# Two-layer trunk of windowed attention, gated recurrence, memory attention and output gating

A Trainium2 kernel in Tile, and a series of changes to it. Each change is traced through the code, then its result is given.

`Stream.run` walks a list of weight and cache blocks: each is loaded by DMA into a "raw" tile, in most cases split by the scalar and vector engines into a high and a low fp16 half, and handed to a unit function. Most units call `proj`, which sums three matmul passes over sixteen chunks in a PSUM bank of tag "pj", and then write results into resident tiles such as `qhl`, `mqhl` or `xres`. Layer-norm work and much of the attention and recurrence work sits in generators on the deque `side`; `pump` advances the head by one step after each unit, and `drain` empties the deque before the first output projection of a layer. The relative bias takes a detour through DRAM: `spread_bias` writes skewed copies of `l_t` into `l_d`, and `load_bias` reads them back per head pair. Tile derives the waits for data from the order in which the code issues accesses, and gives slots to tiles of one tag in the order of their first writes.

## The inputs

The reference program's inputs, by name, type and shape:

~~~text
x_prompt: float32 [1, 256, 2048]
x_sample: float32 [8, 1, 2048]
cache_mem_k: float32 [2, 8, 256, 4, 128]
cache_mem_v: float32 [2, 8, 256, 4, 128]
cache_swa_k: float32 [1, 8, 128, 4, 64]
cache_swa_v: float32 [1, 8, 128, 4, 64]
state_hgrn: float32 [1, 8, 12, 128, 128]
mem_prompt: float32 [1, 256, 2048]
rel_bias: float32 [32, 24]
swa_w_in: float32 [1, 2048, 4608]
swa_sinks: float32 [1, 24]
hg_w_in: float32 [1, 2048, 7168]
hg_lb_logits: float32 [2, 1536]
hg_norm_w: float32 [1, 1536]
w_mem_k: float32 [2, 2048, 512]
w_mem_v: float32 [2, 2048, 512]
w_out: float32 [2, 2048, 2048]
ln_w: float32 [2, 2048]
ln_b: float32 [2, 2048]
~~~

## The kernel

This version passes the check below. Parts that the changes do not touch are left out, as marked.

~~~python
import math
from collections import deque
from contextlib import ExitStack
import numpy as np
import concourse.bass as bass
import concourse.tile as tile
from concourse import mybir
from concourse._compat import with_exitstack
F32 = mybir.dt.float32
F16 = mybir.dt.float16
I32 = mybir.dt.int32
AF = mybir.ActivationFunctionType
ALU = mybir.AluOpType
AX = mybir.AxisListType
P = 128
NC = 16
TP = 256
TS = 8
T = TP + TS
NQ = 12
LROW = P * 287 + 32
NM = 4
HD = 12
SW = 1024.0
SA = 8.0
SP = 1024.0
CP = 1.0 / (SW * SA)
CSWA = 0.125 / (SA * SA)
CMEM = (128.0 ** -0.5) / (SA * SA)
MASKED = -1.0e30
ALPHA = 4.0 ** 0.25
LN_EPS = 1e-5
RMS_EPS = 1e-6
LEVELS = (1, 2, 4, 8, 16, 32, 64)
NMASK = len(LEVELS) * 64
SM_LB = 0
SM_NORM = SM_LB + 2 * HD
SM_LNW = SM_NORM + HD
SM_LNB = SM_LNW + 2 * NC
SM_SINK = SM_LNB + 2 * NC
SM_N = SM_SINK + 26
class Stream:
    def __init__(self, nc, pool, nraw, nsplit):
        self.nc, self.pool = nc, pool
        self.nraw, self.nsplit = nraw, nsplit
        self.units = []
        self.raw = {}
        self.hl = {}
    def add(self, src, fn, scale=SW, pre=None, split=True):
        self.units.append((src, fn, scale, pre, split))
    def parts(self, i):
        n = 4 if i == 0 else 1
        w = 2048 // n
        return [slice(k * w, (k + 1) * w) for k in range(n)]
    def load(self, i):
        t = self.pool.tile([P, 2048], F32, tag="raw", name=f"raw{i}", bufs=self.nraw)
        for k, s in enumerate(self.parts(i)):
            self.nc.sync.dma_start(t[:, s], self.units[i][0][:, s])
            if i == 0:
                self.after_load(k)
        self.raw[i] = t
    def prep(self, i):
        _, _, scale, pre, split = self.units[i]
        raw = self.raw[i]
        if pre is not None:
            pre(raw)
        if not split:
            self.hl[i] = raw
            return
        hl = self.pool.tile([P, 2, 2048], F16, tag="hl", name=f"hl{i}", bufs=self.nsplit)
        for k, s in enumerate(self.parts(i)):
            if i == 0:
                self.before_split(k)
            self.nc.scalar.activation(hl[:, 0, s], raw[:, s], AF.Copy, scale=scale)
            self.nc.vector.scalar_tensor_tensor(
                hl[:, 1, s], raw[:, s], scale, hl[:, 0, s], op0=ALU.mult, op1=ALU.subtract
            )
        self.hl[i] = hl
    def run(self, pump):
        n = len(self.units)
        loaded = prepped = 0
        free = 0
        def loads():
            nonlocal loaded
            while loaded < n and loaded < free + self.nraw:
                self.load(loaded)
                loaded += 1
        loads()
        for i in range(n):
            while prepped < n and prepped < i + self.nsplit:
                self.prep(prepped)
                if self.units[prepped][4] and free == prepped:
                    free += 1
                prepped += 1
                loads()
            self.units[i][1](self.hl.pop(i))
            del self.raw[i]
            while free < prepped and (free <= i or self.units[free][4]):
                free += 1
            loads()
            pump(i)
@with_exitstack
def trunk_kernel(
    ctx: ExitStack,
    tc: tile.TileContext,
    xT: bass.AP,
    memT: bass.AP,
    w_in0: bass.AP,
    w_in1: bass.AP,
# ... lines 110 to 113 left out
    c_mv: bass.AP,
    c_sk: bass.AP,
    c_sv: bass.AP,
    state: bass.AP,
    small: bass.AP,
# ... lines 119 to 122 left out
    sel_d: bass.AP,
    y_o: bass.AP,
    mk_o: bass.AP,
    mv_o: bass.AP,
# ... lines 127 to 131 left out
    ss_o: bass.AP,
    dbg=None,
):
    nc = tc.nc
    mm = nc.tensor.matmul
    cp = ctx.enter_context(tc.tile_pool(name="cp", bufs=1))
    ps = ctx.enter_context(tc.tile_pool(name="ps", bufs=1, space=bass.MemoryType.PSUM))
    dp = ctx.enter_context(tc.tile_pool(name="dp", bufs=1, space=bass.MemoryType.DRAM))
    def bank(tag, bufs, name):
        return ps.tile([P, 512], F32, tag=tag, name=name, bufs=bufs)
    stream = Stream(nc, cp, 3, 3)
    xres = cp.tile([P, NC, T], F32, name="xres")
    small_t = cp.tile([P, SM_N], F32, name="small_t")
    nc.gpsimd.dma_start(small_t, small)
    ident = cp.tile([P, P], F32, name="ident")
    nc.gpsimd.dma_start(ident, ident_d)
    ident16 = cp.tile([P, P], F16, name="ident16")
    l0 = ExitStack()
    pm = l0.enter_context(tc.tile_pool(name="pm", bufs=1))
    rel_t = pm.tile([33, 24], F32, name="rel_t")
    nc.gpsimd.memset(rel_t[32:33], MASKED)
    nc.gpsimd.dma_start(rel_t[0:32], relb)
    oneh_t = pm.tile([33, 383 + P], F32, name="oneh_t")
    nc.scalar.dma_start(oneh_t, onehot_d)
    sinks_t = small_t[: TS * NQ, SM_SINK + 24 :]
    ones_ln = cp.tile([P, P], F32, name="ones_ln")
    nc.vector.memset(ones_ln, 1.0 / 2048.0)
    ones_rms = cp.tile([P, P], F32, name="ones_rms")
    nc.vector.memset(ones_rms, 1.0 / 128.0)
    eps_rms = cp.tile([P, 1], F32, name="eps_rms")
    nc.vector.memset(eps_rms, RMS_EPS)
    nsink = cp.tile([P, 24], F32, name="nsink")
    nsinks = pm.tile([TS * NQ, 2], F32, name="nsinks")
    lb = cp.tile([P, HD], F32, name="lb")
    hl_lb = cp.tile([P, 3, HD], F32, name="hl_lb")
    lbw = cp.tile([P, 4, HD], F32, name="lbw")
    l_t = pm.tile([24, 383], F32, name="l_t")
    l_d = dp.tile([24, LROW], F32, name="l_d")[:, :]
    bias_s = pm.tile([P, 2, NQ], F32, name="bias_s")
    def small_work():
        nc.vector.tensor_copy(ident16, ident)
        nc.vector.tensor_scalar_mul(nsink, small_t[:, SM_SINK : SM_SINK + 24], -1.0)
        nc.vector.tensor_scalar_mul(nsinks, sinks_t, -1.0)
        lg = small_t[:, SM_LB : SM_LB + 2 * HD].rearrange("p (l h) -> p l h", l=2)
        nc.vector.tensor_tensor(lbw[:, 0], lg[:, 0], lg[:, 1], op=ALU.max)
        for l in range(2):
            nc.vector.tensor_tensor(lbw[:, 1 + l], lg[:, l], lbw[:, 0], op=ALU.subtract)
        nc.scalar.activation(lbw[:, 1:3], lbw[:, 1:3], AF.Exp)
        nc.vector.tensor_tensor(lbw[:, 3], lbw[:, 1], lbw[:, 2], op=ALU.add)
        nc.vector.reciprocal(lbw[:, 0], lbw[:, 3])
        nc.vector.tensor_tensor(lbw[:, 1], lbw[:, 1], lbw[:, 0], op=ALU.mult)
        nc.vector.tensor_tensor(lbw[:, 2], lbw[:, 2], lbw[:, 0], op=ALU.mult)
        nc.vector.tensor_tensor(lbw[:, 3], lbw[:, 1], lbw[:, 2], op=ALU.add)
        nc.vector.tensor_tensor(lb, lbw[:, 3], lbw[:, 1], op=ALU.subtract)
        nc.vector.tensor_scalar(hl_lb[:, 0], lb, -0.5, 0.5, op0=ALU.mult, op1=ALU.add)
        nc.vector.tensor_scalar(hl_lb[:, 1], lb, 0.5, -0.5, op0=ALU.mult, op1=ALU.add)
        nc.vector.tensor_tensor(hl_lb[:, 2], lb, hl_lb[:, 0], op=ALU.add)
        lps = bank("sc", 2, "lps")
        mm(lps[:24, :383], rel_t, oneh_t[:, :383], start=True, stop=True)
        nc.vector.tensor_copy(l_t, lps[:24, :383])
        bps = bank("sc", 2, "bps")
        mm(bps[:, :24], oneh_t[:32, 383:], rel_t[:32], start=True, stop=True)
        nc.vector.tensor_copy(bias_s, bps[:, :24].rearrange("p (j a) -> p a j", a=2))
    def split_from(dst_hi, dst_lo, src, scale):
        nc.scalar.activation(dst_hi, src, AF.Copy, scale=scale)
        nc.vector.scalar_tensor_tensor(dst_lo, src, scale, dst_hi, op0=ALU.mult, op1=ALU.subtract)
    xhl = cp.tile([P, 2, NC, T], F16, name="xhl")
    mhl = pm.tile([P, 2, NC, TP], F16, name="mhl")
    mix = cp.tile([P, NC, T], F32, name="mix")
    bhl = cp.tile([P, 2, NC, T], F16, name="bhl")
    mqhl = cp.tile([P, 2, NM, T], F16, name="mqhl")
    mkhl = cp.tile([P, 2, NM, TP], F16, name="mkhl")
    mvhl = cp.tile([P, 2, 2, 512], F16, name="mvhl")
    def load_x(k):
        nc.sync.dma_start(xres[:, 4 * k : 4 * k + 4], xT[:, 4 * k : 4 * k + 4])
    def split_x(k):
        c = slice(4 * k, 4 * k + 4)
        split_from(xhl[:, 0, c], xhl[:, 1, c], xres[:, c], SA)
    stream.after_load, stream.before_split = load_x, split_x
    side = deque()
    def pump(n):
        for _ in range(n):
            while side:
                try:
                    next(side[0])
                    break
                except StopIteration:
                    side.popleft()
            if not side:
                return
    def drain():
        while side:
            for _ in side.popleft():
                pass
    def passes(out, lhs, rhs, start, stop):
        mm(out, lhs(0), rhs(0), start=start, stop=False)
        mm(out, lhs(0), rhs(1), start=False, stop=False)
        mm(out, lhs(1), rhs(0), start=False, stop=stop)
    def proj(hl, src, n, name):
        w = hl.rearrange("p s (c f) -> p s c f", c=NC)
        pt = bank("pj", 2, name)
        for c in range(NC):
            passes(pt[:, :n], lambda s: w[:, s, c], lambda s: src[:, s, c], c == 0, c == NC - 1)
        return pt[:, :n]
    p0 = l0.enter_context(tc.tile_pool(name="p0", bufs=1))
    qhl = p0.tile([P, 2, NQ, T], F16, name="qhl")
    kf = p0.tile([P, 2, T], F32, name="kf")
    khl = p0.tile([P, 2, 2, T], F16, name="khl")
    vf = p0.tile([P, 2, T], F32, name="vf")
    vhl = p0.tile([P, 2, 2, 256], F16, name="vhl")
    vsn = p0.tile([TS, 256], F32, name="vsn")
    tbias = {}
    def spread_bias(g):
        dst = bass.AP(tensor=l_d.tensor, offset=l_d.offset + g * 32 * 287, ap=[[LROW, 24], [288, 32], [1, 287]])
        src = l_t[:, 96 - 32 * g : 383 - 32 * g].unsqueeze(1).to_broadcast([24, 32, 287])
        nc.gpsimd.dma_start(dst, src)
    def load_bias(j):
        if j < NQ and j not in tbias:
            t = p0.tile([P, 2, 256], F32, tag="tb", name=f"tb{j}", bufs=2)
            src = bass.AP(tensor=l_d.tensor, offset=l_d.offset + 2 * j * LROW + 31, ap=[[287, P], [LROW, 2], [1, 256]])
            nc.sync.dma_start(t, src)
            tbias[j] = t
    def k_unit(p):
        def fn(hl):
            pt = proj(hl, xhl, T, f"k{p}")
            nc.scalar.activation(kf[:, p], pt, AF.Copy, scale=CP)
            split_from(khl[:, 0, p], khl[:, 1, p], pt, 1.0 / SW)
            if p == 1:
                nc.gpsimd.dma_start(kp_o, kf[:, :, P:TP])
        return fn
    def v_unit(p):
        def fn(hl):
            pt = proj(hl, xhl, T, f"v{p}")
            nc.scalar.activation(vf[:, p], pt, AF.Copy, scale=CP)
            if p == 1:
                nc.gpsimd.dma_start(vp_o, vf[:, :, P:TP])
            v_rows(p)
        return fn
    def v_rows(p):
        f = slice(p * P, (p + 1) * P)
        pt = bank("pt", 2, f"vt{p}")
        for n in range(2):
            nc.tensor.transpose(pt[:, n * P : (n + 1) * P], vf[:, p, n * P : (n + 1) * P], ident)
        nc.tensor.transpose(pt[:TS, 256:384], vf[:, p, TP:T], ident)
        src = pt[:, :256].rearrange("p (n f) -> p n f", n=2)
        split_from(vhl[:, 0, :, f], vhl[:, 1, :, f], src, SA)
        nc.vector.tensor_copy(vsn[:, f], pt[:TS, 256:384])
    def q_unit(j):
        def fn(hl):
            load_bias(j)
            load_bias(j + 1)
            pt = proj(hl, xhl, T, f"q{j}")
            split_from(qhl[:, 0, j], qhl[:, 1, j], pt, 1.0 / SW)
            side.append(swa_side(j))
        return fn
    def swa_side(j):
        pr = j // 6
        tb = tbias.pop(j)
        s = p0.tile([P, 2, 384], F32, tag="s", name=f"s{j}", bufs=2)
        nm = p0.tile([P, 2, 2], F32, tag="nm", name=f"nm{j}", bufs=2)
        z = p0.tile([P, 2, 2], F32, tag="z", name=f"z{j}", bufs=2)
        es = p0.tile([P, 2, 2], F32, tag="es", name=f"es{j}", bufs=2)
# ... lines 294 to 337 left out
        for a in range(2):
            phl[a] = p0.tile([P, 2, 384], F16, tag="phl", name=f"phl{j}_{a}", bufs=2)
# ... lines 340 to 358 left out
    pss = {}
    def sk_pre(raw):
        v = raw.rearrange("p (r b k) -> p r b k", r=2, b=TS)
        nc.vector.tensor_copy(v[:, :, :, 0], kf[:, :, TP:T])
        nc.gpsimd.dma_start(ks_o, raw)
    def sk_unit(hl):
# ... lines 365 to 378 left out
        st = p0.tile([P, 2, TS, NQ], F32, name="st_s")
# ... lines 380 to 386 left out
        R = TS * NQ
# ... lines 388 to 390 left out
        rows = p0.tile([R, 2, P], F32, name="rows_sb")
        nm = p0.tile([R, 2], F32, name="nm_s")
        z = p0.tile([R, 2], F32, name="z_s")
        es = p0.tile([R, 2], F32, name="es_s")
# ... lines 395 to 408 left out
        phl = p0.tile([P, 2, 2, R], F16, name="phl_s")
        src = pb[:, : 2 * R].rearrange("p (a r) -> p a r", a=2)
        split_from(phl[:, 0], phl[:, 1], src, SP)
        pss["p"] = phl
    def sv_pre(raw):
        v = raw.rearrange("p (b f) -> p b f", b=TS)
        for b in range(TS):
            nc.gpsimd.dma_start(v[0:1, b], vsn[b : b + 1])
        nc.gpsimd.dma_start(vs_o, raw)
    def sv_unit(hl):
        v = hl.rearrange("p s (b f) -> p s b f", b=TS)
        phl = pss["p"]
# ... lines 421 to 437 left out
    def mq_unit(h):
        def fn(hl):
            pt = proj(hl, xhl, T, f"mq{h}")
            split_from(mqhl[:, 0, h], mqhl[:, 1, h], pt, 1.0 / SW)
        return fn
    def mk_unit(l, h):
        def fn(hl):
            pt = proj(hl, mhl, TP, f"mk{l}{h}")
            f = cp.tile([P, TP], F32, tag="ms", name=f"mkf{l}{h}", bufs=2)
            nc.scalar.activation(f, pt, AF.Copy, scale=CP)
            nc.gpsimd.dma_start(mk_o[l, :, h], f)
            split_from(mkhl[:, 0, h], mkhl[:, 1, h], pt, 1.0 / SW)
        return fn
    mvp = {}
    def mv_unit(l, t):
        def fn(hl):
            w = hl.rearrange("p s (c f) -> p s c f", c=4)
            if t == 0:
                mvp[l] = [bank("pj", 2, f"mv{l}{m}") for m in range(2)]
            for m in range(2):
                for c in range(4):
                    cc = 4 * t + c
                    ms = slice(m * P, (m + 1) * P)
                    out = mvp[l][m]
                    mm(out, mhl[:, 0, cc, ms], w[:, 0, c], start=cc == 0, stop=False)
                    mm(out, mhl[:, 0, cc, ms], w[:, 1, c], start=False, stop=False)
                    mm(out, mhl[:, 1, cc, ms], w[:, 0, c], start=False, stop=cc == NC - 1)
            if t == 3:
                for m in range(2):
                    f = cp.tile([P, 512], F32, tag="ms", name=f"mvf{l}{m}", bufs=2)
                    nc.scalar.activation(f, mvp[l][m], AF.Copy, scale=CP)
                    nc.gpsimd.dma_start(mv_o[l, :, m], f)
                    split_from(mvhl[:, 0, m], mvhl[:, 1, m], mvp[l][m], 1.0 / SW)
        return fn
    def memp_side(l, h):
        sc = bank("sc", 2, f"msc{l}{h}")
        s = cp.tile([P, 2, TP], F32, tag="ms", name=f"ms{l}{h}", bufs=2)
        nm = cp.tile([P, 2], F32, tag="mnm", name=f"mnm{l}{h}", bufs=2)
        z = cp.tile([P, 2], F32, tag="mz", name=f"mz{l}{h}", bufs=2)
# ... lines 477 to 491 left out
        phl = cp.tile([P, 2, 512], F16, tag="mphl", name=f"mphl{l}{h}", bufs=2)
# ... lines 493 to 506 left out
    def ck_unit(l, t):
        def fn(hl):
            v = hl.rearrange("p s (b h m) -> p s b h m", b=2, h=NM)
            if t == 0:
                mst["s"] = bank("ms", 1, f"mss{l}")
            sv = mst["s"][:, :128].rearrange("p (m r s) -> p m r s", m=2, s=2)
            for bb in range(2):
                b = 2 * t + bb
                for h in range(NM):
                    for m in range(2):
                        r = b * NM + h
                        ms = slice(m * P, (m + 1) * P)
                        mm(sv[:, m, r], v[:, 0, bb, h, ms], mqhl[:, :, h, TP + b], start=True, stop=False)
                        mm(sv[:, m, r, 0:1], v[:, 1, bb, h, ms], mqhl[:, 0, h, TP + b : TP + b + 1], start=False, stop=True)
            if t == 3:
                mems_soft(l)
        return fn
    def mems_soft(l):
        R = TS * NM
        sv = mst["s"][:, :128].rearrange("p (r s) -> p r s", s=2)
        st = cp.tile([P, 2 * R], F32, tag="mst", name=f"mst{l}")
# ... lines 528 to 531 left out
        rows = cp.tile([R, TP], F32, tag="mrows", name=f"mrows{l}")
        nm = cp.tile([R, 1], F32, tag="mrnm", name=f"mrnm{l}")
        z = cp.tile([R, 1], F32, tag="mrz", name=f"mrz{l}")
# ... lines 535 to 542 left out
        phl = cp.tile([P, 2 * R, 2], F16, tag="msphl", name=f"msphl{l}")
        split_from(phl[:, :, 0], phl[:, :, 1], pb[:, : 2 * R], SP)
        mst["p"] = phl
    def cv_unit(l, t):
        def fn(hl):
            v = hl.rearrange("p s (b m f) -> p s b m f", b=2, m=2)
            R = TS * NM
# ... lines 550 to 553 left out
            for bb in range(2):
                b = 2 * t + bb
                for h in range(NM):
                    r = b * NM + h
                    f = slice(h * P, (h + 1) * P)
                    for m in range(2):
                        mm(ov[:, h, b], v[:, 0, bb, m, f], phl[:, m, r], start=m == 0, stop=False)
                        mm(ov[:, h, b, 0:1], v[:, 1, bb, m, f], phl[:, m, r, 0:1], start=False, stop=m == 1)
            if t == 3:
                so = cp.tile([P, NM, TS], F32, tag="mso", name=f"msos{l}")
                nc.vector.tensor_reduce(so, ov, axis=AX.X, op=ALU.add)
                nc.scalar.activation(mix[:, NQ:, TP:T], so, AF.Copy, scale=1.0 / (SA * SP))
                done[l].add("mem")
        return fn
    def gate_unit(l, j):
        def fn(hl):
            pt = proj(hl, xhl, T, f"g{l}{j}")
            a = cp.tile([P, T], F32, tag="sil", name=f"sil{l}{j}", bufs=3)
            silu2(a, pt)
            fin[l].append((a, j))
            if len(fin[l]) >= 3:
                gate_fin(l)
        return fn
    fin = {0: deque(), 1: deque()}
    done = {0: set(), 1: set()}
    def gate_fin(l):
        a, j = fin[l].popleft()
        while j not in done[l]:
            pump(1)
        assert (("swa" if l == 0 else j) if j < NQ else "mem") in done[l]
        nc.vector.scalar_tensor_tensor(a, a, 0.5 * CP * SA, mix[:, j], op0=ALU.mult, op1=ALU.mult)
        nc.scalar.activation(bhl[:, 0, j], a, AF.Copy)
        nc.vector.tensor_tensor(bhl[:, 1, j], a, bhl[:, 0, j], op=ALU.subtract)
    def silu2(out, pt):
        nc.scalar.activation(out, pt, AF.Tanh, scale=0.5 * CP)
        nc.vector.scalar_tensor_tensor(out, out, 1.0, pt, op0=ALU.add, op1=ALU.mult)
    acc = {}
    def out_unit(l, i):
        def fn(hl):
            if i == 0:
                drain()
                while fin[l]:
                    gate_fin(l)
                for s in range(2):
                    acc[s] = cp.tile([P, T], F32, tag=f"acc{s}", name=f"acc{l}{s}")
            pt = proj(hl, bhl, T, f"o{l}{i}")
            z = xres[:, i]
            nc.vector.scalar_tensor_tensor(z, z, ALPHA / CP, pt, op0=ALU.mult, op1=ALU.add)
            if i == 0:
                first = nc.scalar.activation(acc[1], z, AF.Square)
                nc.scalar.activation(acc[0], z, AF.Copy)
                with tc.issue_after(first.ins):
                    nc.scalar.preload_act_table_set("natural_log_exp_and_others")
            elif i == NC - 1:
                acc[2] = cp.tile([P, T], F32, tag="sq", name=f"sq{l}{i}", bufs=2)
                nc.scalar.activation(acc[2], z, AF.Square)
            else:
                sq = cp.tile([P, T], F32, tag="sq", name=f"sq{l}{i}", bufs=2)
                nc.scalar.activation(sq, z, AF.Square)
                nc.vector.tensor_tensor(acc[0], acc[0], z, op=ALU.add)
                nc.vector.tensor_tensor(acc[1], acc[1], sq, op=ALU.add)
            if i == NC - 1:
                side.append(layer_norm(l))
                if l == 1:
                    drain()
        return fn
    def layer_norm(l):
        pm = bank("sc", 2, f"lnm{l}")
        pq = bank("sc", 2, f"lnq{l}")
        for i, t in enumerate((acc[0], xres[:, NC - 1])):
            mm(pm[:, :T], ones_ln, t, start=i == 0, stop=i == 1)
        for i, t in enumerate((acc[1], acc[2])):
            mm(pq[:, :T], ones_ln, t, start=i == 0, stop=i == 1)
        mean = cp.tile([P, T], F32, tag="mean", name=f"mean{l}")
        rstd = cp.tile([P, T], F32, tag="rstd", name=f"rstd{l}")
        nc.scalar.activation(rstd, pm[:, :T], AF.Square)
        nc.vector.tensor_copy(mean, pm[:, :T])
        eps = LN_EPS / (CP * CP)
        nc.vector.scalar_tensor_tensor(rstd, pq[:, :T], eps, rstd, op0=ALU.add, op1=ALU.subtract)
        r0 = cp.tile([P, T], F32, tag="sq", name=f"r0{l}", bufs=2)
        nc.scalar.activation(r0, rstd, AF.Ln)
        nc.scalar.activation(r0, r0, AF.Exp, scale=-0.5)
        nc.vector.tensor_tensor(rstd, rstd, r0, op=ALU.mult)
        nc.vector.scalar_tensor_tensor(rstd, rstd, -0.5, r0, op0=ALU.mult, op1=ALU.mult)
        nc.vector.scalar_tensor_tensor(rstd, rstd, 1.5, r0, op0=ALU.add, op1=ALU.mult)
        for i in range(NC):
            z = xres[:, i]
            k = l * NC + i
            w, b = (small_t[:, o + k : o + k + 1] for o in (SM_LNW, SM_LNB))
            eng = nc.gpsimd if l == 1 and i >= 9 else nc.vector
            eng.tensor_tensor(z, z, mean, op=ALU.subtract)
            nc.vector.scalar_tensor_tensor(z, z, w, rstd, op0=ALU.mult, op1=ALU.mult)
            nc.scalar.activation(z, z, AF.Identity, bias=b)
            if l == 0:
                split_from(xhl[:, 0, i], xhl[:, 1, i], z, SA)
                if i % 2 == 1:
                    yield
            elif i % 4 == 3 or i >= 13:
                f = i - 3 if i < 12 else (12 if i == 13 else i)
                eng = nc.scalar if i % 2 else nc.sync
                eng.dma_start(y_o[:, f : i + 1], xres[:, f : i + 1])
        if l == 0 and dbg is not None:
            nc.sync.dma_start(dbg, xres)
        yield
    def mem_unit(q):
        def fn(raw):
            v = raw.rearrange("p (c m) -> p c m", c=8)
            split_from(mhl[:, 0, 8 * q : 8 * q + 8], mhl[:, 1, 8 * q : 8 * q + 8], v, SA)
        return fn
    NB0 = {"k": 12, "v": 14, "q": 0, "mq": 16, "g": 20}
    NB1 = {"q": 0, "f": 12, "v": 24, "mq": 36, "g": 40}
    def wb(w, i):
        return w[i].rearrange("p c f -> p (c f)")
    for p in range(2):
        stream.add(wb(w_in0, NB0["k"] + p), k_unit(p))
    for p in range(2):
        stream.add(wb(w_in0, NB0["v"] + p), v_unit(p))
    for q in range(2):
        stream.add(memT[:, 8 * q : 8 * q + 8].rearrange("p c m -> p (c m)"), mem_unit(q), split=False)
    for j in range(NQ):
        stream.add(wb(w_in0, NB0["q"] + j), q_unit(j))
    for h in range(NM):
        stream.add(wb(w_in0, NB0["mq"] + h), mq_unit(h))
    for h in range(NM):
        stream.add(wb(w_mk[0], h), mk_unit(0, h))
    for t in range(4):
        stream.add(wb(w_mv[0], t), mv_unit(0, t))
    def with_side(fn, gens):
        def f(hl):
            fn(hl)
            side.extend(g() for g in gens)
        return f
    n_mem0 = len(stream.units)
    stream.units[n_mem0 - 1] = (
        stream.units[n_mem0 - 1][0],
        with_side(stream.units[n_mem0 - 1][1], [lambda h=h: memp_side(0, h) for h in range(NM)]),
        *stream.units[n_mem0 - 1][2:],
    )
    gates = {0: [lambda j=j: stream.add(wb(w_in0, NB0["g"] + j), gate_unit(0, j)) for j in range(NC)]}
    stream.add(c_sk, sk_unit, SA, sk_pre)
    gates[0][0]()
    gates[0][1]()
    stream.add(c_sv, sv_unit, SA, sv_pre)
    for t in range(4):
        stream.add(c_mk[0, t], ck_unit(0, t), SA)
        gates[0][2 + t]()
    gates[0][6]()
    for t in range(4):
        stream.add(c_mv[0, t], cv_unit(0, t), SA)
        gates[0][7 + t]()
    for j in range(11, NC):
        gates[0][j]()
    for i in range(NC):
        stream.add(wb(w_o[0], i), out_unit(0, i))
    for h in range(NM):
# ... lines 709 to 712 left out
    H = {}
    def open_l1():
        l0.close()
        p1 = l1.enter_context(tc.tile_pool(name="p1", bufs=1))
        H["p"] = p1
        H["mask"] = p1.tile([P, NMASK + P], I32, name="mask_t")
        nc.gpsimd.dma_start(H["mask"], mask_d)
        H["sel"] = p1.tile([2 * TS, TS, P], F16, name="sel_t")
        nc.gpsimd.dma_start(H["sel"], sel_d)
        H["st"] = [p1.tile([P, 4, P], F32, name=f"stt{i}") for i in range(2)]
        for t in H["st"]:
            nc.gpsimd.memset(t, 0.0)
    def f_unit(h):
        def fn(hl):
# ... lines 727 to 732 left out
            if i == 0:
                cur["fg"] = p1.tile([P, 2, T], F32, tag="fg", name=f"fg{h}", bufs=2)
                cur["kk"] = p1.tile([P, 2, T], F32, tag="kk", name=f"kk{h}", bufs=2)
                cur["ks8"] = p1.tile([P, 2, TS], F32, tag="ks8", name=f"ks8{h}", bufs=2)
            fg, kk, ks8 = cur["fg"][:, i], cur["kk"][:, i], cur["ks8"][:, i]
            th = p1.tile([P, T], F32, tag="th", name=f"th{h}", bufs=2)
# ... lines 739 to 745 left out
    def hq_unit(h):
        def fn(hl):
            p1 = H["p"]
            pt = proj(hl, xhl, T, f"hq{h}")
            if h % 2 == 0:
                cur["q"] = p1.tile([P, 2, T], F32, tag="hq", name=f"hqs{h}", bufs=2)
            silu2(cur["q"][:, h % 2], pt)
            if h % 2 == 1:
                side.append(hg_side(h // 2, cur["q"], cur["vn"], cur["fg"], cur["kk"]))
        return fn
    def hv_unit(h):
        def fn(hl):
            p1 = H["p"]
            i = h % 2
            pt = proj(hl, xhl, T, f"hv{h}")
            if i == 0:
                cur["vn"] = p1.tile([P, 2, 2, P], F32, tag="vn", name=f"vn{h}", bufs=2)
                cur["vr"] = p1.tile([2 * TS, 2, P], F16, tag="vr", name=f"vr{h}", bufs=2)
            vt = p1.tile([P, T], F32, tag="vt", name=f"hvt{h}", bufs=2)
            vs = p1.tile([P, 2 * TS], F16, tag="vs", name=f"vs{h}", bufs=2)
            nc.scalar.activation(vt, pt, AF.Copy, scale=CP)
            split_from(vs[:, :TS], vs[:, TS:], pt[:, TP:T], 1.0 / SW)
            hv_rows(h, vt, vs, cur["vn"], cur["vr"])
        return fn
    def hv_rows(h, vt, vs, vn, vr):
        i = h % 2
        pt = bank("pt", 2, f"hvp{h}")
        for c in range(2):
            nc.tensor.transpose(pt[:, c * P : (c + 1) * P], vt[:, c * P : (c + 1) * P], ident)
        nc.scalar.activation(vn[:, i].rearrange("p c v -> p (c v)"), pt[:, :256], AF.Copy)
        p16 = ps.tile([2 * TS, P], F16, tag="pt", name=f"hvr{h}", bufs=2)
        nc.tensor.transpose(p16, vs, ident16)
        nc.vector.tensor_copy(vr[:, i], p16)
    osb = {}
    def hg_side(pi, q, vn, fg, kk):
        p1, mask = H["p"], H["mask"]
        h0 = 2 * pi
        K = kk[:, :, :TP]
        Q = q[:, :, :TP]
        st = H["st"][pi % 2]
        pd = bank("sc", 2, f"hd{pi}")
        for hc in range(4):
            i, s = hc // 2, slice((hc % 2) * P, (hc % 2 + 1) * P)
            mm(pd[:, hc * P : (hc + 1) * P], K[:, i, s], Q[:, i, s], start=True, stop=True)
        nc.vector.copy_predicated(
            st, mask[:, NMASK:].unsqueeze(1).to_broadcast([P, 4, P]), pd.rearrange("p (a t) -> p a t", a=4)
        )
        qa = p1.tile([P, 2, TP], F32, tag="qa", name=f"qa{pi}", bufs=2)
        nc.vector.tensor_tensor(qa, Q, fg[:, :, :TP], op=ALU.mult)
        prod = p1.tile([P, 2 * TP], F32, tag="prod", name=f"prod{pi}", bufs=2)
        f = fg[:, :, :TP].rearrange("p i (n s) -> p i n s", s=2)
        off = 0
        for li, h in enumerate(LEVELS):
            n = TP // (2 * h)
            k4 = K.rearrange("p i (n s t) -> p i n s t", s=2, t=h)
            q4 = qa.rearrange("p i (n s t) -> p i n s t", s=2, t=h)
            sc = bank("sc", 2, f"hs{pi}_{h}")
            for hc in range(4):
                i, c = hc // 2, hc % 2
                blk = slice(c * n // 2, (c + 1) * n // 2)
                mm(sc[:, hc * 64 : (hc + 1) * 64], K[:, i, c * P : (c + 1) * P], q4[:, i, blk, 1], start=True, stop=True)
            mk = mask[:, li * 64 : (li + 1) * 64].rearrange("p (n t) -> p n t", t=h).unsqueeze(1)
            nc.vector.copy_predicated(
                st.rearrange("p a (n s t) -> p a n s t", s=2, t=h)[:, :, :, 1],
                mk.to_broadcast([P, 4, 64 // h, h]),
                sc[:, :256].rearrange("p (a n t) -> p a n t", a=4, t=h),
            )
            nc.vector.tensor_tensor(
                q4[:, :, :, 1], q4[:, :, :, 1], f[:, :, :, 0].unsqueeze(3).to_broadcast([P, 2, n, h]), op=ALU.mult
            )
            nc.vector.tensor_tensor(
                k4[:, :, :, 0], k4[:, :, :, 0], f[:, :, :, 1].unsqueeze(3).to_broadcast([P, 2, n, h]), op=ALU.mult
            )
            nxt = prod[:, off : off + 2 * n].rearrange("p (i n) -> p i n", i=2)
            nc.vector.tensor_tensor(nxt, f[:, :, :, 0], f[:, :, :, 1], op=ALU.mult)
            off += 2 * n
            if h < 64:
# ... lines 823 to 825 left out
        eg = nxt[:, :, 1]
        qe = qa[:, :, P:TP]
        pk = bank("pt", 2, f"pk{pi}")
        for hc in range(4):
            nc.tensor.transpose(pk[:, hc * P : (hc + 1) * P], K[:, hc // 2, (hc % 2) * P : (hc % 2 + 1) * P], ident)
        kn = p1.tile([P, 4, P], F32, tag="kn", name=f"kn{pi}", bufs=1)
        nc.scalar.activation(kn.rearrange("p a k -> p (a k)"), pk, AF.Copy)
# ... lines 833 to 837 left out
        s1 = p1.tile([P, 2, P], F32, tag="s1", name=f"s1{pi}", bufs=2)
        s2 = p1.tile([P, 2, P], F32, tag="s2", name=f"s2{pi}", bufs=2)
# ... lines 840 to 852 left out
        for i in range(2):
            sq = p1.tile([P, T], F32, tag="osq", name=f"osq{pi}{i}", bufs=2)
# ... lines 855 to 868 left out
    def state_unit(pi):
        def fn(raw):
            p1 = H["p"]
            R = raw.rearrange("p (i b v) -> p i b v", i=2, b=TS)
            q, vr, fgs, ks8 = cur["q"], cur["vr"], cur["fg"][:, :, TP:T], cur["ks8"]
            osb[pi] = p1.tile([P, 2, T], F32, tag="osb", name=f"osb{pi}", bufs=2)
            po = bank("ms", 1, f"hos{pi}")
            for i in range(2):
                h = 2 * pi + i
                for g in range(2):
                    pvb = bank("pt", 2, f"vb{h}{g}")
                    for bb in range(4):
                        mm(pvb[:, bb * P : (bb + 1) * P], H["sel"][:, 4 * g + bb], vr[:, i], start=True, stop=True)
                    for bb in range(4):
                        b = 4 * g + bb
                        s = R[:, i, b]
                        nc.scalar.activation(s, s, AF.Copy, scale=fgs[:, i, b : b + 1])
                        nc.vector.scalar_tensor_tensor(
                            s, pvb[:, bb * P : (bb + 1) * P], ks8[:, i, b : b + 1], s, op0=ALU.mult, op1=ALU.add
                        )
                        mm(po[:, i * TS + b : i * TS + b + 1], s, q[:, i, TP + b : TP + b + 1], start=True, stop=True)
            nc.gpsimd.dma_start(ss_o[pi], raw)
            nc.vector.tensor_scalar_mul(osb[pi][:, :, TP:T], po[:, : 2 * TS].rearrange("p (i b) -> p i b", i=2), 0.5 * CP)
        return fn
    for pi in range(HD // 2):
        for part, unit in (("f", f_unit), ("v", hv_unit), ("q", hq_unit)):
            for i in range(2):
                stream.add(wb(w_in1, NB1[part] + 2 * pi + i), unit(2 * pi + i))
        stream.add(state[pi], state_unit(pi), split=False)
    for h in range(NM):
        stream.add(wb(w_in1, NB1["mq"] + h), mq_unit(h))
    def mem1_sides(fn):
        return with_side(fn, [lambda h=h: memp_side(1, h) for h in range(NM)])
    u = stream.units[-1]
    stream.units[-1] = (u[0], mem1_sides(u[1]), *u[2:])
    def g1(j):
        stream.add(wb(w_in1, NB1["g"] + j), gate_unit(1, j))
    for t in range(4):
        stream.add(c_mk[1, t], ck_unit(1, t), SA)
        g1(t)
    for t in range(4):
        stream.add(c_mv[1, t], cv_unit(1, t), SA)
        g1(4 + t)
    for j in range(8, NC):
        g1(j)
    for i in range(NC):
        stream.add(wb(w_o[1], i), out_unit(1, i))
    def after(i):
        if i == 1:
            small_work()
        if 1 <= i < 5:
            spread_bias(i - 1)
        pump(1)
    stream.run(after)
    l1.close()
def _swa_heads():
    out = []
    for j in range(NQ):
        for a in range(2):
            out.append((2 * (j // 6) + a) * 6 + j % 6)
    return out
def _bucket(d):
    n = np.maximum(d, 0)
    nf = np.maximum(n, 1).astype(np.float32)
    big = 16 + (np.log(nf / np.float32(16)) / np.float32(math.log(8.0)) * np.float32(16)).astype(np.int32)
    return np.where(n < 16, n, np.minimum(big, 31))
def _constants():
# ... lines 936 to 944 left out
    s = np.arange(P)
    m = np.zeros((P, NMASK + P), np.int32)
    for i, h in enumerate(LEVELS):
        col = np.arange(64)
        t = (col // h) * 2 * h + h + col % h
        m[:, i * 64 : (i + 1) * 64] = (s[:, None] // (2 * h) == t[None] // (2 * h)) & (s[:, None] % (2 * h) < h)
    m[:, NMASK:] = np.eye(P, dtype=np.int32)
    c["mask"] = m
    sel = np.zeros((2 * TS, TS, P), np.float16)
    for b in range(TS):
# ... lines 955 to 958 left out
def _blocks(w):
    k, n = w.shape
    return np.ascontiguousarray(w.reshape(k // P, P, n // P, P).transpose(2, 1, 0, 3))
# ... lines 962 to 995 left out
OUTS = {
# ... lines 997 to 1011 left out
    def tk(a):
        return a.transpose(2, 1, 0).reshape(1, 1, P, 4, 64)
# ... lines 1014 to 1019 left out
INS = [
# ... lines 1021 to 1023 left out
def kernel(**inputs):
# ... lines 1025 to 1030 left out
    for name in INS:
        a = data[name]
        arrays[f"in_{name}"] = a
        args.append(nc.dram_tensor(f"in_{name}", a.shape, mybir.dt.from_np(a.dtype), kind="ExternalInput").ap())
    for name, shape in OUTS.items():
        args.append(nc.dram_tensor(f"out_{name}", shape, F32, kind="ExternalOutput").ap())
# ... lines 1037 to 1041 left out
~~~

## The check

Each version is built for the chip and then run in the instruction-level simulator with its race detector on. The run must end, and the outputs must be finite and agree with the reference within bounds. A version can fail by a data race (a PSUM bank conflict among them), a semaphore race, a deadlock, NaN or inf, wrong values, a read of memory that it has not written, or a refusal by the build. The simulator fills memory that was never written with NaN and refuses most reads of bytes that still belong to an earlier tile. Tile gives a tile its slot at its first write; tiles of one tag take their slots in the order in which the code first writes them, while other ready work may be reordered; a deadlock over slots is found when the kernel is built.

## Change 1, to the kernel above

~~~diff
--- before.py
+++ after.py
@@ -18,6 +18,7 @@
 TS = 8
 T = TP + TS
 NQ = 12
+WARM = 10
 LROW = P * 287 + 32
 NM = 4
 HD = 12
@@ -49,7 +50,7 @@
     def add(self, src, fn, scale=SW, pre=None, split=True):
         self.units.append((src, fn, scale, pre, split))
     def parts(self, i):
-        n = 4 if i == 0 else 1
+        n = 4 if i < 3 else 1
         w = 2048 // n
         return [slice(k * w, (k + 1) * w) for k in range(n)]
     def load(self, i):
@@ -223,10 +224,11 @@
         while side:
             for _ in side.popleft():
                 pass
+    first_mm = []
     def passes(out, lhs, rhs, start, stop):
         mm(out, lhs(0), rhs(0), start=start, stop=False)
         mm(out, lhs(0), rhs(1), start=False, stop=False)
-        mm(out, lhs(1), rhs(0), start=False, stop=stop)
+        return mm(out, lhs(1), rhs(0), start=False, stop=stop)
     def proj(hl, src, n, name):
         w = hl.rearrange("p s (c f) -> p s c f", c=NC)
         pt = bank("pj", 2, name)
@@ -624,10 +626,10 @@
             mm(pm[:, :T], ones_ln, t, start=i == 0, stop=i == 1)
         for i, t in enumerate((acc[1], acc[2])):
             mm(pq[:, :T], ones_ln, t, start=i == 0, stop=i == 1)
-        mean = cp.tile([P, T], F32, tag="mean", name=f"mean{l}")
-        rstd = cp.tile([P, T], F32, tag="rstd", name=f"rstd{l}")
+        mean = cp.tile([P, T], F32, tag="sil", name=f"mean{l}", bufs=3)
+        rstd = cp.tile([P, T], F32, tag="sil", name=f"rstd{l}", bufs=3)
         nc.scalar.activation(rstd, pm[:, :T], AF.Square)
-        nc.vector.tensor_copy(mean, pm[:, :T])
+        nc.scalar.activation(mean, pm[:, :T], AF.Copy)
         eps = LN_EPS / (CP * CP)
         nc.vector.scalar_tensor_tensor(rstd, pq[:, :T], eps, rstd, op0=ALU.add, op1=ALU.subtract)
         r0 = cp.tile([P, T], F32, tag="sq", name=f"r0{l}", bufs=2)
@@ -648,10 +650,9 @@
                 split_from(xhl[:, 0, i], xhl[:, 1, i], z, SA)
                 if i % 2 == 1:
                     yield
-            elif i % 4 == 3 or i >= 13:
-                f = i - 3 if i < 12 else (12 if i == 13 else i)
-                eng = nc.scalar if i % 2 else nc.sync
-                eng.dma_start(y_o[:, f : i + 1], xres[:, f : i + 1])
+            elif i % 2 == 1 or i == NC - 2:
+                f = i - 1 if i < NC - 2 else i
+                nc.sync.dma_start(y_o[:, f : i + 1], xres[:, f : i + 1])
         if l == 0 and dbg is not None:
             nc.sync.dma_start(dbg, xres)
         yield
~~~

The change loads and splits the first three units in four parts each, puts `mean` and `rstd` of `layer_norm` under tag "sil", copies `mean` on the scalar engine, and sends `y_o` out in smaller pieces on one queue. Two things are to be checked: whether `mean` and `rstd` get "sil" slots that `gate_fin` has released and keep them until their last read, and whether the `y_o` slices cover all sixteen chunks.

`gate_unit` writes one "sil" tile per gate. The last read of it is in `gate_fin`: `nc.vector.tensor_tensor(bhl[:, 1, j], a, bhl[:, 0, j], op=ALU.subtract)`. `out_unit` at `i == 0` runs `while fin[l]:` with `gate_fin(l)`, so all sixteen gate tiles of the layer have had their last reader before `layer_norm` is appended at `i == NC - 1`. There `rstd` is written first and `mean` second: two tiles for three slots. In layer 0 the generator stands at the head of `side` and yields eight times in its chunk loop, one step per unit. The next "sil" write is layer 1's first gate, behind 42 recurrence units and four `mq_unit`. In layer 1 `drain()` runs the generator to its end. Both tiles keep their slots through chunk 15.

For `y_o`, odd `i` from 1 to 13 gives `f = i - 1`, seven slices of two chunks. `i == NC - 2` sends chunk 14 alone, and `i` = 15 sends chunk 15. That is 14 + 1 + 1 = 16 chunks, each issued after its `AF.Identity` write.

Verdict: it passes the check.

Result: the version passed the check.

## Change 2, to the kernel above

~~~diff
--- before.py
+++ after.py
@@ -648,10 +648,9 @@
                 split_from(xhl[:, 0, i], xhl[:, 1, i], z, SA)
                 if i % 2 == 1:
                     yield
-            elif i % 4 == 3 or i >= 13:
-                f = i - 3 if i < 12 else (12 if i == 13 else i)
-                eng = nc.scalar if i % 2 else nc.sync
-                eng.dma_start(y_o[:, f : i + 1], xres[:, f : i + 1])
+            elif i % 2 == 1 or i == NC - 2:
+                f = i - 1 if i < NC - 2 else i
+                nc.sync.dma_start(y_o[:, f : i + 1], xres[:, f : i + 1])
         if l == 0 and dbg is not None:
             nc.sync.dma_start(dbg, xres)
         yield
@@ -668,10 +667,11 @@
         stream.add(wb(w_in0, NB0["k"] + p), k_unit(p))
     for p in range(2):
         stream.add(wb(w_in0, NB0["v"] + p), v_unit(p))
-    for q in range(2):
-        stream.add(memT[:, 8 * q : 8 * q + 8].rearrange("p c m -> p (c m)"), mem_unit(q), split=False)
     for j in range(NQ):
         stream.add(wb(w_in0, NB0["q"] + j), q_unit(j))
+        if j in (6, 9):
+            q = (j - 6) // 3
+            stream.add(memT[:, 8 * q : 8 * q + 8].rearrange("p c m -> p (c m)"), mem_unit(q), split=False)
     for h in range(NM):
         stream.add(wb(w_in0, NB0["mq"] + h), mq_unit(h))
     for h in range(NM):
~~~

The change sends `y_o` out in smaller pieces on the sync queue and moves the two `mem_unit` entries from before the `q_unit` entries to places after the seventh and tenth of them. Two things are to be checked: whether both halves of `mhl` are written before the first `mk_unit` reads them, and whether all four `spread_bias` writes to `l_d` come before the first `load_bias` reads it.

Two k and two v entries are units 0 to 3, and `q_unit(0)` to `q_unit(6)` are units 4 to 10. The `mem_unit` entries become units 11 and 15, and the first `mk_unit` is unit 22. Each `mem_unit` writes eight of the sixteen chunks, so `mhl` is complete before its first reader.

`after(i)` runs behind unit `i`, and `if 1 <= i < 5:` calls `spread_bias(i - 1)`. Groups 0, 1 and 2 follow units 1, 2 and 3; group 3 follows unit 4. But unit 4 is now `q_unit(0)`, whose body begins with `load_bias(j)` and `load_bias(j + 1)`. These two reads of `l_d` stand ahead of `spread_bias(3)` in the program, so Tile holds the write behind the reads.

Partition p reads 256 values from offset 31 + 287p of each row. Group 2 ends at 2·32·287 + 288·31 + 286 = 27582, while partition 96 starts at 27583. Partitions 96 to 127 therefore take 32·2·256 = 16384 values per tile from DRAM that nothing has written, and these are NaN.

Verdict: it produces NaN or inf.

Result: the version produced NaN or inf.

~~~text
NonfiniteError: l_d_89 has 16384 nan elements, 25%
~~~

## Change 3, on top of change 1

~~~diff
--- before.py
+++ after.py
@@ -61,10 +61,8 @@
                 self.after_load(k)
         self.raw[i] = t
     def prep(self, i):
-        _, _, scale, pre, split = self.units[i]
+        _, _, scale, _, split = self.units[i]
         raw = self.raw[i]
-        if pre is not None:
-            pre(raw)
         if not split:
             self.hl[i] = raw
             return
@@ -73,9 +71,11 @@
             if i == 0:
                 self.before_split(k)
             self.nc.scalar.activation(hl[:, 0, s], raw[:, s], AF.Copy, scale=scale)
-            self.nc.vector.scalar_tensor_tensor(
+            lo = self.nc.vector.scalar_tensor_tensor(
                 hl[:, 1, s], raw[:, s], scale, hl[:, 0, s], op0=ALU.mult, op1=ALU.subtract
             )
+            if i == 0:
+                self.first_dve = lo
         self.hl[i] = hl
     def run(self, pump):
         n = len(self.units)
@@ -100,6 +100,8 @@
                 free += 1
             loads()
             pump(i)
+            if prepped < n and self.units[prepped][3] is not None:
+                self.units[prepped][3](self.raw[prepped])
 @with_exitstack
 def trunk_kernel(
     ctx: ExitStack,
@@ -140,7 +142,7 @@
     dp = ctx.enter_context(tc.tile_pool(name="dp", bufs=1, space=bass.MemoryType.DRAM))
     def bank(tag, bufs, name):
         return ps.tile([P, 512], F32, tag=tag, name=name, bufs=bufs)
-    stream = Stream(nc, cp, 3, 3)
+    stream = Stream(nc, cp, 4, 3)
     xres = cp.tile([P, NC, T], F32, name="xres")
     small_t = cp.tile([P, SM_N], F32, name="small_t")
     nc.gpsimd.dma_start(small_t, small)
@@ -152,7 +154,7 @@
     rel_t = pm.tile([33, 24], F32, name="rel_t")
     nc.gpsimd.memset(rel_t[32:33], MASKED)
     nc.gpsimd.dma_start(rel_t[0:32], relb)
-    oneh_t = pm.tile([33, 383 + P], F32, name="oneh_t")
+    oneh_t = cp.tile([33, 383 + P], F32, tag="ms", name="oneh_t", bufs=2)
     nc.scalar.dma_start(oneh_t, onehot_d)
     sinks_t = small_t[: TS * NQ, SM_SINK + 24 :]
     ones_ln = cp.tile([P, P], F32, name="ones_ln")
@@ -166,10 +168,13 @@
     lb = cp.tile([P, HD], F32, name="lb")
     hl_lb = cp.tile([P, 3, HD], F32, name="hl_lb")
     lbw = cp.tile([P, 4, HD], F32, name="lbw")
-    l_t = pm.tile([24, 383], F32, name="l_t")
+    l_t = cp.tile([24, 383], F32, tag="ms", name="l_t", bufs=2)
     l_d = dp.tile([24, LROW], F32, name="l_d")[:, :]
     bias_s = pm.tile([P, 2, NQ], F32, name="bias_s")
     def small_work():
+        with tc.issue_after(stream.first_dve.ins), tc.issue_after(first_mm[0].ins):
+            small_ops()
+    def small_ops():
         nc.vector.tensor_copy(ident16, ident)
         nc.vector.tensor_scalar_mul(nsink, small_t[:, SM_SINK : SM_SINK + 24], -1.0)
         nc.vector.tensor_scalar_mul(nsinks, sinks_t, -1.0)
@@ -209,6 +214,10 @@
         c = slice(4 * k, 4 * k + 4)
         split_from(xhl[:, 0, c], xhl[:, 1, c], xres[:, c], SA)
     stream.after_load, stream.before_split = load_x, split_x
+    warm = cp.tile([P, 512], F16, tag="ms", name="warm", bufs=2)
+    nc.vector.memset(warm, 0.0)
+    for i in range(WARM):
+        mm(bank("pv", 1, f"warm{i}"), warm[:, :P], warm, start=True, stop=True)
     side = deque()
     def pump(n):
         for _ in range(n):
@@ -233,7 +242,8 @@
         w = hl.rearrange("p s (c f) -> p s c f", c=NC)
         pt = bank("pj", 2, name)
         for c in range(NC):
-            passes(pt[:, :n], lambda s: w[:, s, c], lambda s: src[:, s, c], c == 0, c == NC - 1)
+            last = passes(pt[:, :n], lambda s: w[:, s, c], lambda s: src[:, s, c], c == 0, c == NC - 1)
+        first_mm.append(last)
         return pt[:, :n]
     p0 = l0.enter_context(tc.tile_pool(name="p0", bufs=1))
     qhl = p0.tile([P, 2, NQ, T], F16, name="qhl")
@@ -597,7 +607,7 @@
                 while fin[l]:
                     gate_fin(l)
                 for s in range(2):
-                    acc[s] = cp.tile([P, T], F32, tag=f"acc{s}", name=f"acc{l}{s}")
+                    acc[s] = cp.tile([P, T], F32, tag="mphl", name=f"acc{l}{s}", bufs=2)
             pt = proj(hl, bhl, T, f"o{l}{i}")
             z = xres[:, i]
             nc.vector.scalar_tensor_tensor(z, z, ALPHA / CP, pt, op0=ALU.mult, op1=ALU.add)
~~~

The change calls the `pre` hooks from the end of the `run` loop, adds a fourth raw buffer and warm-up matmuls, orders `small_work` with `issue_after`, and moves several tiles to tags "ms" and "mphl". Two things are to be checked: whether `sk_pre` and `sv_pre` each run once on a loaded raw tile before its `prep`, and whether `oneh_t`, `warm` and `l_t` can share two "ms" slots without a circular wait.

After iteration `i` of `run`, `prepped` equals `i + 3`, since `nsplit` is 3. The hook line thus visits each unit from 3 on exactly once, and `prep` of that unit comes in the next iteration. `c_sk` is unit 30 and `c_sv` unit 33, so `sk_pre` runs at the end of iteration 27 and `sv_pre` at the end of iteration 30. The two units below `prepped` are split ones each time, so `free` equals `prepped` and `loads()` has gone four units beyond it. The raw tile is loaded, and `kf` and `vsn` date from units 0 to 3.

The "ms" tiles are first written in the order `oneh_t`, `warm`, `l_t`. Two slots serve the first two. `warm` is read only by the ten warm-up matmuls, which need its memset and the one "pv" slot, each after the previous matmul. Its slot then goes to `l_t`. `oneh_t` ends at the `bps` matmul, which takes the second "sc" slot. Both `issue_after` anchors belong to unit 0 and use no "ms" tile. The next "ms" write is in `mk_unit`, unit 22, after all four `spread_bias` reads. No circle exists there. `acc[1]` and `acc[0]` take the two "mphl" slots after `pump` has issued the last reads of the layer's `memp_side` tiles, and their own last reads, in the first step of `layer_norm`, come before any `memp_side` of the next layer.

Verdict: it passes the check.

Result: the version passed the check.

## Change 4, on top of change 3

~~~diff
--- before.py
+++ after.py
@@ -679,14 +679,19 @@
         stream.add(wb(w_in0, NB0["k"] + p), k_unit(p))
     for p in range(2):
         stream.add(wb(w_in0, NB0["v"] + p), v_unit(p))
-    for q in range(2):
-        stream.add(memT[:, 8 * q : 8 * q + 8].rearrange("p c m -> p (c m)"), mem_unit(q), split=False)
     for j in range(NQ):
         stream.add(wb(w_in0, NB0["q"] + j), q_unit(j))
+        if j in (6, 9):
+            q = (j - 6) // 3
+            stream.add(memT[:, 8 * q : 8 * q + 8].rearrange("p c m -> p (c m)"), mem_unit(q), split=False)
     for h in range(NM):
         stream.add(wb(w_in0, NB0["mq"] + h), mq_unit(h))
+        if h == 0:
+            stream.add(c_sk, sk_unit, SA, sk_pre)
     for h in range(NM):
         stream.add(wb(w_mk[0], h), mk_unit(0, h))
+        if h == 1:
+            stream.add(c_sv, sv_unit, SA, sv_pre)
     for t in range(4):
         stream.add(wb(w_mv[0], t), mv_unit(0, t))
     def with_side(fn, gens):
@@ -701,10 +706,8 @@
         *stream.units[n_mem0 - 1][2:],
     )
     gates = {0: [lambda j=j: stream.add(wb(w_in0, NB0["g"] + j), gate_unit(0, j)) for j in range(NC)]}
-    stream.add(c_sk, sk_unit, SA, sk_pre)
     gates[0][0]()
     gates[0][1]()
-    stream.add(c_sv, sv_unit, SA, sv_pre)
     for t in range(4):
         stream.add(c_mk[0, t], ck_unit(0, t), SA)
         gates[0][2 + t]()
@@ -794,15 +797,7 @@
         K = kk[:, :, :TP]
         Q = q[:, :, :TP]
         st = H["st"][pi % 2]
-        pd = bank("sc", 2, f"hd{pi}")
-        for hc in range(4):
-            i, s = hc // 2, slice((hc % 2) * P, (hc % 2 + 1) * P)
-            mm(pd[:, hc * P : (hc + 1) * P], K[:, i, s], Q[:, i, s], start=True, stop=True)
-        nc.vector.copy_predicated(
-            st, mask[:, NMASK:].unsqueeze(1).to_broadcast([P, 4, P]), pd.rearrange("p (a t) -> p a t", a=4)
-        )
         qa = p1.tile([P, 2, TP], F32, tag="qa", name=f"qa{pi}", bufs=2)
-        nc.vector.tensor_tensor(qa, Q, fg[:, :, :TP], op=ALU.mult)
         prod = p1.tile([P, 2 * TP], F32, tag="prod", name=f"prod{pi}", bufs=2)
         f = fg[:, :, :TP].rearrange("p i (n s) -> p i n s", s=2)
         off = 0
@@ -925,10 +920,11 @@
     for i in range(NC):
         stream.add(wb(w_o[1], i), out_unit(1, i))
     def after(i):
-        if i == 1:
+        if i == 2:
             small_work()
-        if 1 <= i < 5:
-            spread_bias(i - 1)
+        if 2 <= i < 4:
+            spread_bias(2 * i - 4)
+            spread_bias(2 * i - 3)
         pump(1)
     stream.run(after)
     l1.close()
~~~

The change moves the `mem_unit`, `sk_unit` and `sv_unit` entries, runs `small_work` and `spread_bias` at other steps, and takes the `pd` matmuls, their `copy_predicated` and the `qa` product out of `hg_side`. Two things are to be checked: whether all `spread_bias` writes to `l_d` precede the first `load_bias`, and whether `qa` and the diagonal of `st` hold the current pair's values before they are read.

Two k and two v entries are units 0 to 3, and `q_unit(0)` is unit 4. `after(2)` runs `small_work`, which writes `l_t`, then `spread_bias(0)` and `spread_bias(1)`; `after(3)` runs groups 2 and 3. The first `load_bias` comes in unit 4, so all four writes to `l_d` precede it.

In `hg_side`, `qa` is now only allocated before the level loop. The level loop starts with `h` = 1: `q4` is a view of `qa`, and `mm(sc[:, hc * 64 : (hc + 1) * 64], ...)` takes `q4[:, i, blk, 1]` as its moving operand. That read is the first access to `qa`; its first write, the multiply by `f[:, :, :, 0]`, follows it. `p1` opens after `l0.close()` has given back `pm` and `p0`, so for pair 0 the matmul reads bytes that no write to `qa` has claimed and that can still belong to tiles of those layer-0 pools.

A second fault is the diagonal of `st`. Each level mask needs `s[:, None] % (2 * h) < h`, while every `t` of the level is at least h modulo 2h, so `s` never equals `t` and the memset's 0.0 stays. That spoils values only, whereas the read of `qa` is refused at pair 0's first level matmul.

Verdict: it reads memory that it has not written, or goes out of bounds.

Result: the version read memory that it had not written, or went out of bounds.

~~~text
RuntimeError: Attempt to read data for sbuf tensor qa0_5994 (id: 387) accessed memory that's potentially conflicting with
  - kf_124 (line 250, id: 31)
~~~
